# Two-layer hybrid block: retention, Fourier and pooling branches with adaptive normalization

A Trainium2 kernel in Tile, and a series of changes to it. Each change is traced through the code, then its result is given.

Each of two layers normalizes and modulates the tokens, runs retention, Fourier and pooling branches, merges them under sigmoid gates and projects the sum back onto a residual. `stream` walks weight blocks in chunks of two K tiles: it loads four chunks ahead on `nc.sync`, splits each into a high and a low F32R part two chunks ahead, and issues three matmuls per product through `mm3`. Small work is woven between the products: `mix` emits branch steps by an estimated clock, and `bg` builds the gates and the second layer's adaptive shifts and gains with vector work. Intermediates share the single tag `g` of the 40-slot pool `gp`, while PSUM is divided into five `acc` and three `mx` banks. Tile generates the semaphores and slot waits, and `manual_schedule` keeps the tensor engine in code order.

## The inputs

The reference program's inputs, by name, type and shape:

~~~text
x: float32 [1, 256, 2048]
c: float32 [1, 2048]
ctx: float32 [1, 256, 2048]
c_ctx: float32 [2048]
w_ada: float32 [2, 2048, 6144]
b_ada: float32 [2, 6144]
norm_g: float32 [2, 2048]
w_in: float32 [2, 2048, 12288]
w_fourier: float32 [2, 4, 128, 128]
w_pool: float32 [2, 4, 128, 128]
pool_scale: float32 [2, 512]
ret_decay_logit: float32 [2, 2, 8]
w_up_fourier: float32 [2, 512, 2048]
w_up_pool: float32 [2, 512, 2048]
w_up_ret: float32 [2, 1024, 2048]
w_out: float32 [2, 2048, 2048]
final_norm_g: float32 [2048]
~~~

## The kernel

This version passes the check below. Parts that the changes do not touch are left out, as marked.

~~~python
import math
from collections import deque
from contextlib import ExitStack
import numpy as np
import concourse.bass as bass
import concourse.tile as tile
from concourse import mybir
from concourse._compat import with_exitstack
F32 = mybir.dt.float32
F32R = mybir.dt.float32r
BF16 = mybir.dt.bfloat16
AF = mybir.ActivationFunctionType
ALU = mybir.AluOpType
AX = mybir.AxisListType
PSUM = bass.MemoryType.PSUM
P = 128
D = 2048
KT = D // P
DEPTH = 2
NTOK = 512
SEQ = 256
HEADS = 8
DK = 128
EPS = 1e-6
QSCALE = DK ** -0.5
C_FX, C_FG, C_PX, C_PG = 0, 512, 1024, 1536
C_Q, C_K, C_V, C_RG, C_MG = 2048, 3072, 4096, 5120, 6144
V_BADA = 0
V_G = V_BADA + DEPTH * 48
V_PS = V_G + DEPTH * KT
V_C = V_PS + DEPTH * 4
V_LG = V_C + KT * 2
V_N = V_LG + DEPTH * 16
@with_exitstack
def hybrid_kernel(ctx: ExitStack, tc: tile.TileContext, a: dict, out: bass.AP):
    nc = tc.nc
    V, S, T, G = nc.vector, nc.scalar, nc.tensor, nc.gpsimd
    n_name = [0]
    def nm(s):
        n_name[0] += 1
        return f"{s}_{n_name[0]}"
    const = ctx.enter_context(tc.tile_pool(name="const", bufs=1))
    st = ctx.enter_context(tc.tile_pool(name="st", bufs=1))
    hm = ctx.enter_context(tc.tile_pool(name="hm", bufs=2 * KT))
    sm = ctx.enter_context(tc.tile_pool(name="sm", bufs=8))
    accp = ctx.enter_context(tc.tile_pool(name="accp", bufs=5, space=PSUM))
    mxp = ctx.enter_context(tc.tile_pool(name="mxp", bufs=3, space=PSUM))
    def acc():
        return accp.tile([P, 512], F32, tag="acc", name=nm("acc"))
    def mx():
        return mxp.tile([P, 512], F32, tag="mx", name=nm("mx"))
    def gen(dtype=F32):
        return gp.tile([P, 512], dtype, tag="g", name=nm("g"))
    def hmt(dtype=F32R):
        return hm.tile([P, 512], dtype, tag="hm", name=nm("hm"))
    ident = const.tile([P, P], F32, name="ident")
    vec = const.tile([P, V_N], F32, name="vec")
    nc.sync.dma_start(out=vec, in_=a["vecs"])
    nc.gpsimd.dma_start(out=ident, in_=a["c_ident"])
    cw = const.tile([P, 4], F32, name="cw")
    nc.gpsimd.dma_start(out=cw, in_=a["c_w"])
    ones = const.tile([P, P], F32, name="ones")
    V.memset(ones, 1.0)
    ones_r = const.tile([P, P], F32R, name="ones_r")
    S.activation(ones_r, ones, AF.Copy)
    epst = const.tile([P, 1], F32, name="epst")
    V.memset(epst, EPS)
    sc = const.tile([P, KT, 2], F32, name="sc")
    S.activation(sc.rearrange("p k s -> p (k s)"), vec[:, V_C:V_C + 2 * KT], AF.Silu)
    b1 = const.tile([P, DEPTH, KT], F32, name="b1")
# ... lines 71 to 73 left out
    lg = const.tile([P, DEPTH, 2, 8], F32, name="lg")
    wst = const.tile([P, DEPTH, 2, 2, 8], F32, name="wst")
    def decay_constants():
        nlg = DEPTH * 16
        lgx = vec[:, V_LG:V_LG + nlg]
        lgf = lg.rearrange("p l d h -> p (l d h)")
        def tiny(name):
            return sm.tile([P, nlg], F32, tag="tiny", name=nm(name))
        t_abs, t_e, t_d, t_s, t_s2, t_p = (tiny("t") for _ in range(6))
        V.tensor_scalar(t_abs, lgx, -1.0, None, op0=ALU.mult)
        V.tensor_tensor(t_abs, t_abs, lgx, op=ALU.max)
        yield
        S.activation(t_e, t_abs, AF.Exp, scale=-1.0)
        yield
        V.tensor_scalar(t_d, t_e, 2.0, None, op0=ALU.add)
        V.reciprocal(t_d, t_d)
        yield
        V.tensor_tensor(t_s, t_e, t_d, op=ALU.mult)
        yield
        V.tensor_tensor(t_s2, t_s, t_s, op=ALU.mult)
        yield
        V.tensor_scalar(t_p, t_s2, 2.0 / 17.0, 2.0 / 15.0, op0=ALU.mult, op1=ALU.add)
        for c in (13, 11, 9, 7, 5, 3, 1):
            V.tensor_tensor(t_p, t_p, t_s2, op=ALU.mult)
            yield
            V.tensor_scalar(t_p, t_p, 2.0 / c, None, op0=ALU.add)
            yield
        V.tensor_tensor(t_p, t_p, t_s, op=ALU.mult)
        yield
        V.tensor_scalar(lgf, lgx, 0.0, None, op0=ALU.min)
        V.tensor_tensor(lgf, lgf, t_p, op=ALU.subtract)
        yield
        for l in range(DEPTH):
            for t in range(2):
                for d in range(2):
                    V.tensor_scalar(wst[:, l, t, d, :], lg[:, l, d, :], cw[:, 2 * t + d:2 * t + d + 1], None, op0=ALU.mult)
        wstf = wst.rearrange("p l t d h -> p (l t d h)")
        S.activation(wstf, wstf, AF.Exp)
        yield
        V.tensor_scalar(wstf, wstf, QSCALE, None, op0=ALU.mult)
    gs = [const.tile([P, KT, 2], F32, name=f"gs{l}") for l in range(DEPTH)]
    sh = [const.tile([P, KT, 2], F32, name=f"sh{l}") for l in range(DEPTH)]
    def mm3(ps, A, B, first, last):
        (ah, al), (bh, bl) = A, B
        T.matmul(ps, ah, bh, start=first, stop=False)
        T.matmul(ps, ah, bl, start=False, stop=False)
        T.matmul(ps, al, bh, start=False, stop=last)
    def wview(name, l, c0, width):
        return a[name][l].rearrange("(k p) c -> p k c", p=P)[:, :, c0:c0 + width]
    bg = deque()
    class Steps:
        def __init__(self):
            self.q, self.now, self.free, self.pace = deque(), 0.0, 0.0, 1.0
        def append(self, fn, gap=2.0, after=5.0):
            self.q.append((fn, gap, self.now + after))
        def passed(self, us):
            self.now += us
            while self.q and self.now >= max(self.free, self.q[0][2]):
                fn, gap, ready = self.q.popleft()
                self.free = max(self.free, ready) + gap * self.pace
                fn()
        def flush(self):
            while self.q:
                self.q.popleft()[0]()
    mix = Steps()
    class Block:
        def __init__(self, wsrc, nkt, width, units, act, done, before=None, keep=None):
            self.wsrc, self.nkt, self.width, self.units, self.act, self.done = wsrc, nkt, width, units, act, done
            self.before, self.keep = before, keep
            self.ps = None
        def load(self, k0):
            if self.keep and self.keep[k0] is not None:
                return None
            raw = st.tile([P, 2, 512], F32, tag="raw", bufs=4, name=nm("raw"))
            nc.sync.dma_start(out=raw[:, :, 0:self.width], in_=self.wsrc[:, k0:k0 + 2, :])
            return raw
        def split(self, k0, raw):
            if raw is None:
                return self.keep[k0]
            if self.keep is None:
                hi = st.tile([P, 2, 512], F32R, tag="whi", bufs=3, name=nm("whi"))
                lo = st.tile([P, 2, 512], F32R, tag="wlo", bufs=3, name=nm("wlo"))
                w = self.width
                S.activation(hi[:, :, 0:w], raw[:, :, 0:w], AF.Copy)
                V.tensor_tensor(lo[:, :, 0:w], raw[:, :, 0:w], hi[:, :, 0:w].bitcast(F32), op=ALU.subtract)
                return [(hi[:, kk, :], lo[:, kk, :]) for kk in range(2)]
            parts = []
            for kk in range(2):
                hi, lo = hmt(), gen(F32R)
                S.activation(hi, raw[:, kk, :], AF.Copy)
                V.tensor_tensor(lo, raw[:, kk, :], hi.bitcast(F32), op=ALU.subtract)
                parts.append((hi, lo))
            self.keep[k0] = parts
            return parts
        def products(self, k0, w):
            last = k0 + 2 == self.nkt
            if k0 == 0:
                if self.before:
                    self.before()
                self.ps = [None] * len(self.units)
            for u, (kind, c0, t0, n) in enumerate(self.units):
                if k0 == 0:
                    self.ps[u] = acc()
                ps = self.ps[u][:, 0:n]
                for kk in range(2):
                    kt = k0 + kk
                    wh, wl = w[kk]
                    if kind == "T":
                        mm3(ps, self.act(kt, t0, P), (wh[:, c0:c0 + n], wl[:, c0:c0 + n]), kt == 0, last and kk == 1)
                    else:
                        mm3(ps, (wh[:, c0:c0 + P], wl[:, c0:c0 + P]), self.act(kt, t0, n), kt == 0, last and kk == 1)
                if last:
                    self.done(u, self.ps[u])
                mix.passed(6 * n / 2400)
    def stream(blocks):
        chunks = [(b, k0) for b in blocks for k0 in range(0, b.nkt, 2)]
        n = len(chunks)
        raws, parts = {}, {}
        def ahead(i):
            if i < n:
                raws[i] = chunks[i][0].load(chunks[i][1])
        def prepare(i):
            if i < n:
                parts[i] = chunks[i][0].split(chunks[i][1], raws.pop(i))
        for i in range(4):
            ahead(i)
        for i in range(2):
            prepare(i)
        yield
        for i in range(n):
            prepare(i + 2)
            ahead(i + 4)
            chunks[i][0].products(chunks[i][1], parts.pop(i))
            if i > 5 and i % 8 in (1, 3, 5, 6, 7) and bg:
                bg.popleft()()
    h = [None] * KT
    with tc.tile_pool(name="start", bufs=1) as sp:
        sc32 = sp.tile([P, KT, 32], F32, tag="sc32", name="sc32")
        V.memset(sc32, 0.0)
        V.tensor_copy(sc32[:, :, 0:2], sc)
        wada = a["w_ada"][0].rearrange("(k p) c -> p k c", p=P)
        NF = 3
        width = 512 + NF * P
        wa, w0, wsp = {}, {}, []
        def load_ada(kb):
            for q in range(4):
                n = 2 * kb + (q == 3)
                tag, bufs = (("raw", 4) if n % 3 < 2 else ("bgraw", 2)) if q in (0, 3) else (("whi", 3), ("wlo", 3))[q - 1]
                w = st.tile([P, 2, 512], F32, tag=tag, bufs=bufs, name=nm("wa")).rearrange("p a (k i c) -> p (a k) i c", i=2, c=P)
                for i in range(2):
                    nc.sync.dma_start(out=w[:, :, i, :], in_=wada[:, 4 * q:4 * q + 4, i * D + kb * P:i * D + (kb + 1) * P])
                wa[kb, q] = w
        def load_first(kb):
            raw = sp.tile([P, 2, width], F32, tag="w0", bufs=2, name=nm("w0"))
            nc.sync.dma_start(out=raw[:, :, 0:512], in_=wview("w_in", 0, C_V, 512)[:, kb:kb + 2, :])
            nc.sync.dma_start(out=raw[:, :, 512:], in_=wview("w_in", 0, C_RG, NF * P)[:, kb:kb + 2, :])
            w0[kb], w0[kb + 1] = raw[:, 0, :], raw[:, 1, :]
        def first_products(kb, units):
            (whi, wlo), (hh, hl) = wsp[kb], h[kb]
            first, last = kb == 0, kb == KT - 1
            for u in units:
                if u < 4:
                    ts_ = slice(u * P, (u + 1) * P)
                    mm3(v0_acc[u], (hh[:, ts_], hl[:, ts_]), (whi[:, 0:512], wlo[:, 0:512]), first, last)
                else:
                    cs_ = slice(512 + (u - 4) * P, 512 + (u - 3) * P)
                    mm3(rg_acc[u - 4], (whi[:, cs_], wlo[:, cs_]), h[kb], first, last)
        def ada(kb):
            both = mx()
            ps = both[:, 0:2 * P]
            for kt in range(KT):
                g4 = kt % 4
                T.matmul(ps[32 * g4:32 * g4 + 32, :], sc32[:, kt, :], wa[kb, kt // 4][:, kt % 4, :, :].rearrange("p i c -> p (i c)"),
                         start=kt < 4, stop=kt >= KT - 4, tile_position=(0, 32 * g4))
            asb = sp.tile([P, 2 * P], F32, tag="asb", bufs=2, name=nm("asb"))
            V.tensor_copy(asb, ps)
            return both[:, 2 * P:], asb
        decays = decay_constants()
        xn = []
        for t in range(4):
            src = a["ctx"] if t < 2 else a["x"]
            xt = [hmt(F32) for _ in range(4)]
            for j in range(4):
                nc.sync.dma_start(out=xt[j], in_=src[0, (t % 2) * P:(t % 2 + 1) * P, 512 * j:512 * j + 512])
            xn.append(xt)
        load_ada(0)
        load_first(0)
        load_ada(1)
        xnT = sp.tile([P, KT, 512], F32, tag="xnT", name="xnT")
        def normalize(t):
            ss = sm.tile([P, 4], F32, tag="sst", name=nm("ss"))
            for j in range(4):
                junk = sp.tile([P, 512], BF16, tag="junk", bufs=2, name=nm("junk"))
                S.activation(junk, xn[t][j], AF.Square, accum_out=ss[:, j:j + 1])
            rs = sm.tile([P, 1], F32, tag="rs", name=nm("rs"))
            V.tensor_reduce(rs, ss, axis=AX.X, op=ALU.add)
            S.activation(rs, rs, AF.Sqrt, scale=1.0 / D, bias=epst)
            V.reciprocal(rs, rs)
            for j in range(4):
                V.tensor_scalar(xn[t][j], xn[t][j], rs, None, op0=ALU.mult)
        def transposed_in(t):
            for q4 in range(4):
                pt = mx() if q4 % 2 else acc()
                for i in range(4):
                    T.transpose(pt[:, i * P:(i + 1) * P], xn[t][q4][:, i * P:(i + 1) * P], ident)
                eng = V.tensor_copy if q4 == 1 else S.copy
                eng(xnT[:, 4 * q4:4 * q4 + 4, t * P:(t + 1) * P], pt.rearrange("p (k c) -> p k c", k=4))
        for t in range(5):
            if t < 4:
                normalize(t)
            if t:
                transposed_in(t - 1)
        started = ada(0)
        v0_acc = [acc() for _ in range(4)]
        rg_acc = [acc(), mx(), mx()]
        for kb in range(KT):
            if kb % 2 == 0 and kb + 2 < KT:
                load_first(kb + 2)
            if kb + 2 < KT:
                load_ada(kb + 2)
            pst, asb = started if kb == 0 else ada(kb)
            if kb:
                first_products(kb - 1, range(2))
            for i in range(2):
                T.transpose(pst[:, i * P:(i + 1) * P], asb[:, i * P:(i + 1) * P], ident)
            red = sm.tile([P, 2, 2], F32, tag="red", name=nm("red"))
            V.tensor_reduce(red, pst.rearrange("p (i g r) -> p i r g", i=2, g=4)[:, :, 0:2, :], axis=AX.X, op=ALU.add)
            V.tensor_scalar(sh[0][:, kb, :], red[:, 0, :], vec[:, V_BADA + kb:V_BADA + kb + 1], None, op0=ALU.add)
            V.tensor_scalar(gs[0][:, kb, :], red[:, 1, :], b1[:, 0, kb:kb + 1], vec[:, V_G + kb:V_G + kb + 1], op0=ALU.add, op1=ALU.mult)
            h32 = sp.tile([P, 512], F32, tag="h32", bufs=2, name=nm("h32"))
            for s in range(2):
                V.tensor_scalar(h32[:, s * SEQ:(s + 1) * SEQ], xnT[:, kb, s * SEQ:(s + 1) * SEQ],
                                gs[0][:, kb, s:s + 1], sh[0][:, kb, s:s + 1], op0=ALU.mult, op1=ALU.add)
            hh, hl = hmt(), hmt()
            S.activation(hh, h32, AF.Copy)
            V.tensor_tensor(hl, h32, hh.bitcast(F32), op=ALU.subtract)
            h[kb] = (hh, hl)
            whi = sp.tile([P, width], F32R, tag="w0h", bufs=3, name=nm("w0h"))
            wlo = sp.tile([P, width], F32R, tag="w0l", bufs=3, name=nm("w0l"))
            S.activation(whi, w0[kb], AF.Copy)
            V.tensor_tensor(wlo, w0[kb], whi.bitcast(F32), op=ALU.subtract)
            wsp.append((whi, wlo))
            if kb:
                first_products(kb - 1, range(2, 4 + NF))
            for _ in range(2):
                next(decays, None)
        first_products(KT - 1, range(4 + NF))
        for _ in decays:
            pass
    gp = ctx.enter_context(tc.tile_pool(name="gp", bufs=40))
    g = gen
    def split(src, n=512, new=gen):
        if n <= 256:
            both = new(F32R)
            hh, hl = both[:, 0:256], both[:, 256:]
        else:
            hh, hl = new(F32R), new(F32R)
        S.activation(hh[:, 0:n], src[:, 0:n], AF.Copy)
        V.tensor_tensor(hl[:, 0:n], src[:, 0:n], hh[:, 0:n].bitcast(F32), op=ALU.subtract)
        return hh, hl
    gates = {}
    def bg_chunk(l, cols, vecs, finish):
        accs, raws = {}, {}
        todo = [(ci, c0, k0) for ci, c0 in enumerate(cols) for k0 in range(0, KT, 2)]
        def load(i):
            if i < len(todo):
                _, c0, k0 = todo[i]
                raws[i] = st.tile([P, 2, 512], F32, tag="bgraw", bufs=2, name=nm("bgraw"))
                nc.gpsimd.dma_start(out=raws[i], in_=wview("w_ada", l, c0, 512)[:, k0:k0 + 2, :])
        def unit(i):
            ci, _, k0 = todo[i]
            def run():
                if i == 0:
                    load(0)
                load(i + 1)
                raw = raws.pop(i)
                for kk in range(2):
                    for v in vecs:
                        s = sc[:, k0 + kk, v:v + 1]
                        if k0 + kk == 0:
                            accs[ci, v] = st.tile([P, 512], F32, tag="bga", bufs=4, name=nm("bga"))
                            V.tensor_scalar(accs[ci, v], raw[:, kk, :], s, None, op0=ALU.mult)
                        else:
                            V.scalar_tensor_tensor(accs[ci, v], raw[:, kk, :], s, accs[ci, v], op0=ALU.mult, op1=ALU.add)
            return run
        bg.extend(unit(i) for i in range(len(todo)))
        bg.append(lambda: None)
        bg.append(lambda: mix.append(lambda: finish(accs)))
    def bg_gate(l, j, vecs):
        c0 = 2 * D + 512 * j
        def finish(accs):
            bt = g()
            nc.gpsimd.dma_start(out=bt, in_=a["b_ada"][l, c0:c0 + 512].partition_broadcast(P))
            parts = {v: split(accs[0, v]) for v in vecs}
            def total(v):
                ps = mx()
                for i, part in enumerate(parts[v]):
                    T.matmul(ps, ones_r, part, start=i == 0, stop=i == 1)
                gt = g()
                V.tensor_tensor(gt, ps, bt, op=ALU.add)
                gates[l, v, j] = gt
            for v in vecs:
                mix.append(lambda v=v: total(v))
        bg_chunk(l, [c0], vecs, finish)
    def bg_mod(l, j):
        def finish(accs):
            ps = mx()
            for i in range(2):
                for v in range(2):
                    q = 2 * i + v
                    T.matmul(ps[32 * q:32 * q + 32, :], ones[:, 0:32], accs[i, v], start=True, stop=True, tile_position=(0, 32 * q))
            sb = g()
            S.copy(sb, ps)
            def spread():
                pt = mx()
                for i in range(4):
                    T.transpose(pt[:, i * P:(i + 1) * P], sb[:, i * P:(i + 1) * P], ident)
                vw = pt.rearrange("p (k i v r) -> p k i v r", k=4, i=2, v=2)
                ks = slice(4 * j, 4 * j + 4)
                o = V_BADA + 48 * l + 4 * j
                V.tensor_tensor(sh[l][:, ks, :], vw[:, :, 0, :, 0], vec[:, o:o + 4].unsqueeze(2).to_broadcast([P, 4, 2]), op=ALU.add)
                V.tensor_tensor(gs[l][:, ks, :], vw[:, :, 1, :, 0], b1[:, l, ks].unsqueeze(2).to_broadcast([P, 4, 2]), op=ALU.add)
                og = V_G + KT * l + 4 * j
                V.tensor_tensor(gs[l][:, ks, :], gs[l][:, ks, :], vec[:, og:og + 4].unsqueeze(2).to_broadcast([P, 4, 2]), op=ALU.mult)
            mix.append(spread)
        bg_chunk(l, [512 * j, D + 512 * j], (0, 1), finish)
    xres, h1 = {}, {}
    def layer(l):
        last = l == DEPTH - 1
        tok0, ntok = (0, NTOK) if not last else (SEQ, SEQ)
        seqs = (0, 1) if not last else (1,)
        tiles = (0, 1, 2, 3) if not last else (2, 3)
        blocks = []
        def hact(kt, t0, n):
            if l == 0:
                return tuple(x[:, t0:t0 + n] for x in h[kt])
            s, o = divmod(t0, SEQ)
            return tuple(x[:, o:o + n] for x in h1[kt, s])
        def flat(tiles_):
            return lambda kt, t0, n: tuple(x[:, t0:t0 + n] for x in tiles_[kt])
        def tblock(c0, tls, done):
            blocks.append(Block(wview("w_in", l, c0, 512), KT, 512, [("T", 0, t * P, 512) for t in tls], hact, lambda u, ps: done(tls[u], ps)))
        def fblock(c0, n, done):
            blocks.append(Block(wview("w_in", l, c0, n * P), KT, n * P, [("F", i * P, tok0, ntok) for i in range(n)], hact, done))
        def start_at_block(fn):
            i = len(blocks)
            def attach():
                old = blocks[i].before
                blocks[i].before = (lambda: (old(), fn())) if old else fn
            later.append(attach)
        later = []
        def blocks_pace(i):
            later.append(lambda: setattr(blocks[i], "before", lambda: setattr(mix, "pace", 0.65)))
        def silu(ps):
            o = g()
            S.activation(o[:, 0:ntok], ps[:, 0:ntok], AF.Silu)
            return o
        def evac(ps):
            o = g()
            S.copy(o, ps)
            return o
        cst = {}
        def retention_constants():
            for n in ("rope", "dpos", "dneg", "dcr"):
                cst[n] = g()
                nc.gpsimd.dma_start(out=cst[n], in_=a["c_" + n])
        rope_r = {}
        def rope_a(src, t):
            rope4 = cst["rope"].rearrange("p (t k c) -> p t k c", t=2, k=2)
            o, r2 = src[t], g()
            pv = o.rearrange("p (h f x c) -> p h f x c", h=4, f=2, x=2)
            rv = r2.rearrange("p (h f x c) -> p h f x c", h=4, f=2, x=2)
            sv = rope4[:, t - 2, 1, :].rearrange("p (f x c) -> p f x c", f=2, x=2)
            for x in range(2):
                G.tensor_tensor(rv[:, :, :, x, :], pv[:, :, :, 1 - x, :], sv[:, :, x, :].unsqueeze(1).to_broadcast([P, 4, 2, 32]), op=ALU.mult)
            rope_r[t] = r2
        def rope_b(src, t):
            rope4 = cst["rope"].rearrange("p (t k c) -> p t k c", t=2, k=2)
            o = src[t]
            ov = o.rearrange("p (h c) -> p h c", h=4)
            V.tensor_tensor(ov, ov, rope4[:, t - 2, 0, :].unsqueeze(1).to_broadcast([P, 4, P]), op=ALU.mult)
            V.tensor_tensor(o, o, rope_r.pop(t), op=ALU.add)
        silu_r, o_r, y_r = {}, {}, {}
        def gated(hd):
            if hd in silu_r and hd in o_r:
                yt, sr = o_r.pop(hd), silu_r.pop(hd)
                def product():
                    V.tensor_tensor(yt[:, 0:ntok], yt[:, 0:ntok], sr[:, 0:ntok], op=ALU.mult)
                def parts():
                    y_r[hd] = split(yt, ntok)
                mix.append(product, gap=0.8, after=0)
                mix.append(parts, gap=0.8, after=0)
        class Half:
            def __init__(self, half):
                self.half = half
                self.v, self.k, self.q = {}, {}, {}
                self.kT, self.qT, self.st, self.dec, self.at = {}, {}, {}, {}, {}
                self.osb, self.sq = {}, {}
            def v_done(self, t, ps):
                self.v[t] = evac(ps)
# ... lines 474 to 515 left out
            def heads_T(self, src, tls, dst, hd):
                n = len(tls) * P
                pt = mx()
                for i, t in enumerate(tls):
                    T.transpose(pt[:, i * P:(i + 1) * P], src[t][:, hd * P:(hd + 1) * P], ident)
                dst[hd] = g()
                S.copy(dst[hd][:, 0:n], pt[:, 0:n])
            def decayed(self, d):
                self.kd = []
                for t in range(2):
                    o = g()
                    V.tensor_tensor(o.rearrange("p (h c) -> p h c", h=4), self.k[t].rearrange("p (h c) -> p h c", h=4),
                                    wst[:, l, t, d, 4 * self.half:4 * self.half + 4].unsqueeze(2).to_broadcast([P, 4, P]), op=ALU.mult)
                    self.kd.append(o)
            def state(self, d):
                ps = mx()
                for hh in range(4):
                    c = slice(hh * P, (hh + 1) * P)
                    for t in range(2):
                        T.matmul(ps[:, c], self.kd[t][:, c], self.v[t][:, c], start=t == 0, stop=t == 1)
                self.st[d] = evac(ps)
            def decays_a(self, hh):
                hd = 4 * self.half + hh
                lf, lb = lg[:, l, 0, hd:hd + 1], lg[:, l, 1, hd:hd + 1]
                E, qd = g(), g()
                V.tensor_scalar(E, cst["dpos"], lf, None, op0=ALU.mult)
                V.scalar_tensor_tensor(E, cst["dneg"], lb, E, op0=ALU.mult, op1=ALU.add)
                S.activation(qd[:, 0:SEQ], cst["dcr"][:, 0:SEQ], AF.Exp, scale=lf)
                S.activation(qd[:, SEQ:], cst["dcr"][:, SEQ:], AF.Exp, scale=lb)
                S.activation(E, E, AF.Exp)
                self.dec[hh] = E, qd
            def decays_b(self, hh):
                E, qd = self.dec[hh]
                for jt in range(2):
                    dd = E[:, jt * 384:jt * 384 + P]
                    G.tensor_tensor(dd, dd, ident, op=ALU.add)
                q0 = SEQ - tok0
                qv = self.qT[hh][:, q0:q0 + SEQ]
                qd3 = qd.rearrange("p (d i) -> p d i", d=2)
                G.tensor_tensor(qd3, qd3, qv.unsqueeze(1).to_broadcast([P, 2, SEQ]), op=ALU.mult)
            def scores(self, hh):
                E = self.dec[hh][0]
                for s in seqs:
                    ps = mx()
                    qs = self.qT[hh][:, s * SEQ - tok0:s * SEQ - tok0 + SEQ]
                    for jt in range(2):
                        k0 = s * SEQ + jt * P
                        T.matmul(ps[:, jt * SEQ:(jt + 1) * SEQ], self.kT[hh][:, k0:k0 + P], qs, start=True, stop=True)
                    self.at[hh, s] = g()
                    V.scalar_tensor_tensor(self.at[hh, s], ps, QSCALE, E, op0=ALU.mult, op1=ALU.mult)
            def attend(self, hh):
                c = slice(hh * P, (hh + 1) * P)
                qd = self.dec.pop(hh)[1]
                po = mx()
                for s in seqs:
                    o = po[:, s * SEQ - tok0:s * SEQ - tok0 + SEQ]
                    at = self.at.pop((hh, s))
                    for jt in range(2):
# ... lines 574 to 580 left out
            def squares(self, hh):
                osb, o2 = self.osb[hh]
                G.tensor_tensor(o2[:, 0:ntok], osb[:, 0:ntok], osb[:, 0:ntok], op=ALU.mult)
                self.sq[hh] = split(o2, ntok)
            def norm_a(self, hh):
                o2 = self.osb[hh][1]
                pm = mx()
                for i, part in enumerate(self.sq.pop(hh)):
                    T.matmul(pm[:, 0:ntok], ones_r, part[:, 0:ntok], start=i == 0, stop=i == 1)
                S.activation(o2[:, 0:ntok], pm[:, 0:ntok], AF.Sqrt, scale=1.0 / DK, bias=epst)
            def norm_b(self, hh):
                osb, o2 = self.osb.pop(hh)
                V.reciprocal(o2[:, 0:ntok], o2[:, 0:ntok])
                V.tensor_tensor(osb[:, 0:ntok], osb[:, 0:ntok], o2[:, 0:ntok], op=ALU.mult)
                hd = 4 * self.half + hh
                o_r[hd] = osb
                gated(hd)
        def rg_done(hd, ps):
            silu_r[hd] = silu(ps)
            gated(hd)
        halves = [Half(0), Half(1)]
        start_at_block(retention_constants)
        if last:
            blocks_pace(len(blocks) + 2)
        for i, hf in enumerate(halves):
            if last:
                tblock(C_Q + 512 * i, tiles, hf.q_done)
                tblock(C_V + 512 * i, (0, 1, 2, 3), hf.v_done)
                tblock(C_K + 512 * i, (0, 1, 2, 3), hf.k_done)
            else:
                if i:
                    tblock(C_V + 512 * i, (0, 1, 2, 3), hf.v_done)
                tblock(C_K + 512 * i, (0, 1, 2, 3), hf.k_done)
                tblock(C_Q + 512 * i, tiles, hf.q_done)
        hd = 0 if last else len(rg_acc)
        while hd < HEADS:
            n = min(4, HEADS - hd)
# ... lines 618 to 620 left out
        def branch(b, wname, nkt, y, first):
            gt = {}
            for j in range(4):
                def gate_done(i, ps, j=j):
                    o = g()
                    S.activation(o[:, 0:ntok], ps[:, 0:ntok], AF.Sigmoid)
                    gt[j, i] = o
                def up_done(i, ps, j=j):
                    o, d = gt.pop((j, i)), 4 * j + i
                    V.tensor_tensor(o[:, 0:ntok], ps[:, 0:ntok], o[:, 0:ntok], op=ALU.mult)
                    if first:
                        merged[d] = o
                    else:
                        G.tensor_tensor(merged[d][:, 0:ntok], merged[d][:, 0:ntok], o[:, 0:ntok], op=ALU.add)
                if j == 1 and b == (2 if last else 0):
                    start_at_block(lambda: [bg_gate(l, jj, seqs) for jj in range(4)])
                fblock(C_MG + b * D + 512 * j, 4, gate_done)
                blocks.append(Block(wview(wname, l, 512 * j, 512), nkt, 512, [("F", i * P, 0, ntok) for i in range(4)],
                                    lambda kt, t0, n: tuple(x[:, t0:t0 + n] for x in y[kt]), up_done, before=mix.flush if j == 0 else None))
        branch(2, "w_up_ret", 8, y_r, True)
        ufx, silu_f, y_f = {}, {}, {}
        ft = {}
        def fourier_constants():
            for n in ("wf", "ccsc", "cs"):
                ft[n] = g()
            nc.gpsimd.dma_start(out=ft["wf"].rearrange("p (g c) -> p g c", g=4), in_=a["w_fourier"][l].rearrange("g p c -> p g c"))
            nc.gpsimd.dma_start(out=ft["ccsc"][:, 0:2 * P], in_=a["c_ccsc"])
            nc.gpsimd.dma_start(out=ft["cs"].rearrange("p (t c) -> p t c", t=2), in_=a["c_cs"].rearrange("t p c -> p t c"))
        def fx_done(t, ps):
            ufx[t] = evac(ps)
        def channel_maps():
            wf, ccsc = ft.pop("wf"), ft.pop("ccsc")
            for i in range(2):
                ps = mx()
                T.matmul(ps, ccsc[:, i * P:(i + 1) * P], wf, start=True, stop=True)
                ft["c", i] = evac(ps)
        def positions(gi):
            ps = mx()
            for s in seqs:
                o = ps[:, s * SEQ - tok0:s * SEQ - tok0 + SEQ]
                for jt in range(2):
                    T.matmul(o, ufx[2 * s + jt][:, gi * P:(gi + 1) * P], ft["cs"][:, jt * SEQ:(jt + 1) * SEQ], start=jt == 0, stop=jt == 1)
            ft["z", gi] = g()
            S.copy(ft["z", gi][:, 0:ntok], ps[:, 0:ntok])
# ... lines 665 to 677 left out
        def mirrored(gi):
            y, y3, b3 = ft.pop(("y", gi))
            V.tensor_tensor(y3[:, :, P + 1:], y3[:, :, P - 1:0:-1], b3[:, :, ::-1], op=ALU.subtract)
            V.tensor_tensor(y3[:, :, 1:P], y3[:, :, 1:P], b3, op=ALU.add)
            yt = silu_f.pop(gi)
            V.tensor_tensor(yt[:, 0:ntok], y[:, 0:ntok], yt[:, 0:ntok], op=ALU.mult)
            y_f[gi] = split(yt, ntok)
        def fg_done(i, ps):
            silu_f[i] = silu(ps)
            if i == 3:
                for n in range(6):
                    if n < 4:
                        mix.append(lambda n=n: positions(n))
                    if 1 <= n < 5:
                        mix.append(lambda n=n: channels(n - 1))
                    if n > 1:
                        mix.append(lambda n=n: mirrored(n - 2), gap=1.0)
        start_at_block(fourier_constants)
        tblock(C_FX, tiles, fx_done)
        start_at_block(lambda: mix.append(channel_maps))
        fblock(C_FG, 4, fg_done)
        branch(0, "w_up_fourier", 4, y_f, False)
        upx, silu_p, y_p = {}, {}, {}
        pc = {}
        def pool_constants():
            pc["w"] = g()
            nc.gpsimd.dma_start(out=pc["w"].rearrange("p (g c) -> p g c", g=4), in_=a["w_pool"][l].rearrange("g p c -> p g c"))
        def pool_matrix(gi):
            if gi < 4:
                raw, pc[gi] = g(), g(F32R)
                nc.gpsimd.dma_start(out=raw, in_=a["c_pool"][gi])
                S.activation(pc[gi], raw, AF.Copy)
                pc["n", gi] = g()
                for s in seqs:
                    nc.gpsimd.dma_start(out=pc["n", gi][:, s * SEQ - tok0:s * SEQ - tok0 + SEQ], in_=a["c_cnt"][gi].partition_broadcast(P))
        def px_done(t, ps):
            hi, lo = g(F32R), g(F32R)
            S.activation(hi, ps, AF.Copy)
            V.tensor_tensor(lo, ps, hi.bitcast(F32), op=ALU.subtract)
            upx[t] = hi, lo
        def windows(gi):
            pool_matrix(gi + 1)
            pmat, cnt = pc.pop(gi), pc.pop(("n", gi))
            ps = mx()
            for s in seqs:
                o = ps[:, s * SEQ - tok0:s * SEQ - tok0 + SEQ]
                for jt in range(2):
                    for i, part in enumerate(upx[2 * s + jt]):
                        T.matmul(o, part[:, gi * P:(gi + 1) * P], pmat[:, jt * SEQ:(jt + 1) * SEQ], start=jt + i == 0, stop=jt + i == 2)
            V.tensor_tensor(cnt[:, 0:ntok], ps[:, 0:ntok], cnt[:, 0:ntok], op=ALU.mult)
            pc["p", gi] = cnt
        def pooled(gi):
            po = mx()
            T.matmul(po[:, 0:ntok], pc["w"][:, gi * P:(gi + 1) * P], pc.pop(("p", gi))[:, 0:ntok], start=True, stop=True)
            yt = silu_p.pop(gi)
            o = V_PS + 4 * l + gi
            V.scalar_tensor_tensor(yt[:, 0:ntok], po[:, 0:ntok], vec[:, o:o + 1], yt[:, 0:ntok], op0=ALU.mult, op1=ALU.mult)
            y_p[gi] = split(yt, ntok)
        def pg_done(i, ps):
            silu_p[i] = silu(ps)
            if i == 3:
                for n in range(5):
                    if n < 4:
                        mix.append(lambda n=n: windows(n))
                    if n:
                        mix.append(lambda n=n: pooled(n - 1))
        tblock(C_PX, tiles, px_done)
        start_at_block(lambda: (pool_constants(), pool_matrix(0)))
        fblock(C_PG, 4, pg_done)
        branch(1, "w_up_pool", 4, y_p, False)
        m, sst, rs = {}, {}, {}
        def split_merged(d):
            m[d] = split(merged.pop(d), ntok, hmt)
        def out_start():
            while bg:
                bg.popleft()()
            mix.flush()
            for d in range(KT):
                split_merged(d)
        def projected(j, t, ps):
            if l == 0:
                xin = xins.pop((j, t))
            else:
                xin = xres[t, j]
            xo = g()
            V.tensor_tensor(xo, ps, gates[l, t // 2, j], op=ALU.mult)
            V.tensor_tensor(xo, xo, xin, op=ALU.add)
            if j == 0:
                sst[t] = sm.tile([P, 4], F32, tag="sst", name=nm("sst"))
            junk = g()
            S.activation(junk, xo, AF.Square, accum_out=sst[t][:, j:j + 1])
            if j == 3:
                r = sm.tile([P, 1], F32, tag="rs", name=nm("rs"))
# ... lines 771 to 774 left out
            return xo
        def project(j, tls, done, before=None, keep=None):
            blocks.append(Block(wview("w_out", l, 512 * j, 512), KT, 512, [("T", 0, t * P - tok0, 512) for t in tls],
                                flat(m), lambda u, ps: done(j, tls[u], ps), before, keep))
        if last:
            xg, fgs = {}, {}
            def final_gains():
                for j in range(4):
                    fgs[j] = g()
                    nc.gpsimd.dma_start(out=fgs[j], in_=a["final_norm_g"][512 * j:512 * j + 512].partition_broadcast(P))
# ... lines 785 to 801 left out
        else:
            xins, xn_, xT = {}, {}, {}
            def transposed(j, s, c2):
                o = g()
                pt = mx()
                for c in range(2):
                    for t in range(2):
                        cc = 2 * c2 + c
                        T.transpose(pt[:, (2 * c + t) * P:(2 * c + t + 1) * P], xn_[2 * s + t, j][:, cc * P:(cc + 1) * P], ident)
                S.copy(o, pt)
                xT[s, 2 * j + c2] = o
            def row_scale(s):
                ps = mx()
                for t in range(2):
                    rb = g()[:, 0:P]
                    V.tensor_scalar(rb, ones, rs[2 * s + t], None, op0=ALU.mult)
                    T.matmul(ps[:, t * P:(t + 1) * P], rb, ident, start=True, stop=True)
                xT[s] = g()
                S.copy(xT[s][:, 0:SEQ], ps[:, 0:SEQ])
                xts[s, 0] = scaled(s, 0)
            def scaled(s, kt):
                xt = xT[s, kt // 2][:, (kt % 2) * SEQ:(kt % 2 + 1) * SEQ]
                G.tensor_tensor(xt, xt, xT[s][:, 0:SEQ], op=ALU.mult)
                return xt
            def next_h(s, kt):
                if kt + 1 < KT:
                    xts[s, kt + 1] = scaled(s, kt + 1)
                xt = xts.pop((s, kt))
                S.activation(xt, xt, AF.Identity, scale=gs[1][:, kt, s:s + 1], bias=sh[1][:, kt, s:s + 1])
                h1[kt, s] = split(xt, SEQ, hmt)
            xts = {}
            def load_x(j, tls):
                for t in tls:
                    xins[j, t] = g()
                    src = a["ctx"] if t < 2 else a["x"]
                    nc.gpsimd.dma_start(out=xins[j, t], in_=src[0, (t % 2) * P:(t % 2 + 1) * P, 512 * j:512 * j + 512])
# ... lines 838 to 913 left out
_DIRECT = ["x", "ctx", "w_ada", "b_ada", "w_in", "w_fourier", "w_pool", "w_up_fourier", "w_up_pool", "w_up_ret", "w_out", "final_norm_g"]
def kernel(**inputs):
# ... lines 916 to 918 left out
    def cols(v):
        return [np.ascontiguousarray(r.reshape(-1, P).T) for r in v]
    vecs = np.concatenate(
        cols(i["b_ada"]) + cols(i["norm_g"]) + cols(i["pool_scale"])
        + [np.stack([i["c_ctx"].reshape(KT, P).T, i["c"][0].reshape(KT, P).T], axis=2).reshape(P, 2 * KT)]
        + [np.broadcast_to(i["ret_decay_logit"].reshape(1, -1), (P, DEPTH * 16))],
        axis=1,
# ... lines 926 to 928 left out
    arrays.update(_constants())
    nc = _bacc.Bacc("TRN2", target_bir_lowering=False, num_devices=1)
    feed, aps = {}, {}
    for name, v in arrays.items():
        feed[f"in_{name}_dram"] = v
        aps[name] = nc.dram_tensor(f"in_{name}_dram", v.shape, mybir.dt.from_np(v.dtype), kind="ExternalInput").ap()
    o = nc.dram_tensor("out_0_dram", (1, SEQ, D), F32, kind="ExternalOutput").ap()
    with tile.TileContext(nc) as tc:
        with tc.manual_schedule(engines={mybir.EngineType.PE}):
            hybrid_kernel(tc, aps, o)
    r = _run(nc, [feed], core_ids=[0])
    return r.results[0]["out_0_dram"]
~~~

## The check

Each version is built for the chip and then run in the instruction-level simulator with its race detector on. The run must end, and the outputs must be finite and agree with the reference within bounds. A version can fail by a data race (a PSUM bank conflict among them), a semaphore race, a deadlock, NaN or inf, wrong values, a read of memory that it has not written, or a refusal by the build. The simulator fills memory that was never written with NaN and refuses most reads of bytes that still belong to an earlier tile. Tile gives a tile its slot at its first write; tiles of one tag take their slots in the order in which the code first writes them, while other ready work may be reordered; a deadlock over slots is found when the kernel is built.

## Change 1, to the kernel above

~~~diff
--- before.py
+++ after.py
@@ -113,11 +113,12 @@
         V.tensor_scalar(wstf, wstf, QSCALE, None, op0=ALU.mult)
     gs = [const.tile([P, KT, 2], F32, name=f"gs{l}") for l in range(DEPTH)]
     sh = [const.tile([P, KT, 2], F32, name=f"sh{l}") for l in range(DEPTH)]
+    at = {}
     def mm3(ps, A, B, first, last):
         (ah, al), (bh, bl) = A, B
         T.matmul(ps, ah, bh, start=first, stop=False)
         T.matmul(ps, ah, bl, start=False, stop=False)
-        T.matmul(ps, al, bh, start=False, stop=last)
+        at["product"] = T.matmul(ps, al, bh, start=False, stop=last)
     def wview(name, l, c0, width):
         return a[name][l].rearrange("(k p) c -> p k c", p=P)[:, :, c0:c0 + width]
     bg = deque()
@@ -339,7 +340,11 @@
             if i < len(todo):
                 _, c0, k0 = todo[i]
                 raws[i] = st.tile([P, 2, 512], F32, tag="bgraw", bufs=2, name=nm("bgraw"))
-                nc.gpsimd.dma_start(out=raws[i], in_=wview("w_ada", l, c0, 512)[:, k0:k0 + 2, :])
+                dma = nc.sync.dma_start(out=raws[i], in_=wview("w_ada", l, c0, 512)[:, k0:k0 + 2, :])
+                if "background" not in at:
+                    at["background"] = dma
+                    tc.add_manual_dep(dma.ins, at["product"].ins.name, mybir.DependencyInfo(mybir.DependencyClass.Sync, mybir.DependencyReason.DATA),
+                                      reason="not before the first products")
         def unit(i):
             ci, _, k0 = todo[i]
             def run():
@@ -698,25 +703,28 @@
         fblock(C_FG, 4, fg_done)
         branch(0, "w_up_fourier", 4, y_f, False)
         upx, silu_p, y_p = {}, {}, {}
-        pc = {}
+        pc, ahead_ = {}, 3 if last else 2
         def pool_constants():
             pc["w"] = g()
             nc.gpsimd.dma_start(out=pc["w"].rearrange("p (g c) -> p g c", g=4), in_=a["w_pool"][l].rearrange("g p c -> p g c"))
         def pool_matrix(gi):
             if gi < 4:
-                raw, pc[gi] = g(), g(F32R)
-                nc.gpsimd.dma_start(out=raw, in_=a["c_pool"][gi])
-                S.activation(pc[gi], raw, AF.Copy)
-                pc["n", gi] = g()
-                for s in seqs:
-                    nc.gpsimd.dma_start(out=pc["n", gi][:, s * SEQ - tok0:s * SEQ - tok0 + SEQ], in_=a["c_cnt"][gi].partition_broadcast(P))
+                pc[gi] = g(F32R)
+                nc.gpsimd.dma_start(out=pc[gi], in_=a["c_pool"][gi].bitcast(F32R))
+                if not last or gi % 2 == 0:
+                    cnt = g()
+                    for i in range(2):
+                        nc.gpsimd.dma_start(out=cnt[:, i * SEQ:(i + 1) * SEQ], in_=a["c_cnt"][gi + i if last else gi].partition_broadcast(P))
+                    pc["n", gi] = cnt[:, 0:ntok]
+                    if last:
+                        pc["n", gi + 1] = cnt[:, SEQ:]
         def px_done(t, ps):
             hi, lo = g(F32R), g(F32R)
             S.activation(hi, ps, AF.Copy)
             V.tensor_tensor(lo, ps, hi.bitcast(F32), op=ALU.subtract)
             upx[t] = hi, lo
         def windows(gi):
-            pool_matrix(gi + 1)
+            pool_matrix(gi + ahead_)
             pmat, cnt = pc.pop(gi), pc.pop(("n", gi))
             ps = mx()
             for s in seqs:
@@ -724,11 +732,11 @@
                 for jt in range(2):
                     for i, part in enumerate(upx[2 * s + jt]):
                         T.matmul(o, part[:, gi * P:(gi + 1) * P], pmat[:, jt * SEQ:(jt + 1) * SEQ], start=jt + i == 0, stop=jt + i == 2)
-            V.tensor_tensor(cnt[:, 0:ntok], ps[:, 0:ntok], cnt[:, 0:ntok], op=ALU.mult)
+            V.tensor_tensor(cnt, ps[:, 0:ntok], cnt, op=ALU.mult)
             pc["p", gi] = cnt
         def pooled(gi):
             po = mx()
-            T.matmul(po[:, 0:ntok], pc["w"][:, gi * P:(gi + 1) * P], pc.pop(("p", gi))[:, 0:ntok], start=True, stop=True)
+            T.matmul(po[:, 0:ntok], pc["w"][:, gi * P:(gi + 1) * P], pc.pop(("p", gi)), start=True, stop=True)
             yt = silu_p.pop(gi)
             o = V_PS + 4 * l + gi
             V.scalar_tensor_tensor(yt[:, 0:ntok], po[:, 0:ntok], vec[:, o:o + 1], yt[:, 0:ntok], op0=ALU.mult, op1=ALU.mult)
@@ -742,7 +750,7 @@
                     if n:
                         mix.append(lambda n=n: pooled(n - 1))
         tblock(C_PX, tiles, px_done)
-        start_at_block(lambda: (pool_constants(), pool_matrix(0)))
+        start_at_block(lambda: (pool_constants(), [pool_matrix(gi) for gi in range(ahead_)]))
         fblock(C_PG, 4, pg_done)
         branch(1, "w_up_pool", 4, y_p, False)
         m, sst, rs = {}, {}, {}
~~~

The change moves background `w_ada` loads to `nc.sync` with a manual dependency on the first, loads `c_pool` straight into F32R tiles, pairs last-layer counts in one tile, and fetches pool matrices two or three ahead. Two things are to be checked: whether `gp`'s 40 slots hold the tiles `pool_matrix` writes ahead until `windows` frees some, and whether the manual dependency orders the first `bgraw` load after `at["product"]` without a cycle.

In the last layer `tiles` is `(2, 3)`. When the block `C_PG` begins, `gp` holds eight `xres[t, j]` tiles, sixteen `merged[d]`, four `gates` and four `hi`/`lo` tiles of `upx`: 32. The gates are finished because their 40 `bg` entries need 64 of the 100 chunks since branch 2's second gate block. `start_at_block` then writes `pc["w"]`, `pc[0]`, `pc[1]`, `pc[2]` and two `cnt` tiles: 38. Two `silu` calls make 40, and unit 2's `o = g()` has no slot.

The next slot is freed by the matmuls of `windows(0)`, the last readers of `pc[0]`. `pg_done` appends that step with `after=5.0`, and each unit passes 0.64, so it follows the next block's whole first chunk. That chunk needs four `acc` banks. Of five, two still hold units 2 and 3 of `C_PG`, so its fourth unit waits for `silu`. The tensor engine keeps code order, so `windows(0)` stays behind that unit, and the circle is closed.

The manual dependency names an `mm3` matmul already emitted that reads nothing from `bgraw`; it adds no cycle.

Verdict: it deadlocks.

Result: the version deadlocked.

~~~text
DeadlockException: Deadlock detected!
Tile g_2820_17486 (needed by I-17487, InstActivation from kernel.py::434) is waiting for a slot of tag 'g' of pool 'gp' (bufs=40); all of that tag's slots are held by g_1633_10096, g_1636_10108, g_1683_10398, g_1685_10409, g_1731_10698, g_1733_10709, g_1771_10886, g_1774_10901, g_2275_13822, g_2276_13830, g_2277_13838, g_2278_13846, g_2329_14221, g_2330_14229, g_2331_14237, g_2332_14245, g_2387_14632, g_2388_14640, g_2389_14648, g_2390_14656, g_2392_14661, g_2442_15039, g_2443_15047, g_2444_15055, g_2445_15063, g_2470_15213, g_2551_15673, g_2649_16286, g_2780_17216, g_2781_17217, g_2782_17226, [cut]
[cut]
~~~

## Change 2, to the kernel above

~~~diff
--- before.py
+++ after.py
@@ -204,7 +204,7 @@
             prepare(i + 2)
             ahead(i + 4)
             chunks[i][0].products(chunks[i][1], parts.pop(i))
-            if i > 5 and i % 8 in (1, 3, 5, 6, 7) and bg:
+            if i % 8 in (1, 3, 5, 6, 7) and bg:
                 bg.popleft()()
     h = [None] * KT
     with tc.tile_pool(name="start", bufs=1) as sp:
@@ -216,13 +216,13 @@
         width = 512 + NF * P
         wa, w0, wsp = {}, {}, []
         def load_ada(kb):
-            for q in range(4):
-                n = 2 * kb + (q == 3)
-                tag, bufs = (("raw", 4) if n % 3 < 2 else ("bgraw", 2)) if q in (0, 3) else (("whi", 3), ("wlo", 3))[q - 1]
-                w = st.tile([P, 2, 512], F32, tag=tag, bufs=bufs, name=nm("wa")).rearrange("p a (k i c) -> p (a k) i c", i=2, c=P)
-                for i in range(2):
-                    nc.sync.dma_start(out=w[:, :, i, :], in_=wada[:, 4 * q:4 * q + 4, i * D + kb * P:i * D + (kb + 1) * P])
-                wa[kb, q] = w
+            for i in range(2):
+                for q in range(2):
+                    n = 2 * kb + (i if q else 0)
+                    tag, bufs = (("raw", 4) if n % 3 < 2 else ("bgraw", 2)) if i == q else (("whi", 3) if i else ("wlo", 3))
+                    w = st.tile([P, 2, 512], F32, tag=tag, bufs=bufs, name=nm("wa")).rearrange("p a (b c) -> p (a b) c", c=P)
+                    nc.sync.dma_start(out=w, in_=wada[:, 8 * q:8 * q + 8, i * D + kb * P:i * D + (kb + 1) * P])
+                    wa[kb, i, q] = w
         def load_first(kb):
             raw = sp.tile([P, 2, width], F32, tag="w0", bufs=2, name=nm("w0"))
             nc.sync.dma_start(out=raw[:, :, 0:512], in_=wview("w_in", 0, C_V, 512)[:, kb:kb + 2, :])
@@ -241,14 +241,16 @@
         def ada(kb):
             both = mx()
             ps = both[:, 0:2 * P]
-            for kt in range(KT):
-                g4 = kt % 4
-                T.matmul(ps[32 * g4:32 * g4 + 32, :], sc32[:, kt, :], wa[kb, kt // 4][:, kt % 4, :, :].rearrange("p i c -> p (i c)"),
-                         start=kt < 4, stop=kt >= KT - 4, tile_position=(0, 32 * g4))
+            for i in range(2):
+                for kt in range(KT):
+                    g4 = kt % 4
+                    T.matmul(ps[32 * g4:32 * g4 + 32, i * P:(i + 1) * P], sc32[:, kt, :], wa[kb, i, kt // 8][:, kt % 8, :],
+                             start=kt < 4, stop=kt >= KT - 4, tile_position=(0, 32 * g4))
             asb = sp.tile([P, 2 * P], F32, tag="asb", bufs=2, name=nm("asb"))
             V.tensor_copy(asb, ps)
             return both[:, 2 * P:], asb
         decays = decay_constants()
+        load_ada(0)
         xn = []
         for t in range(4):
             src = a["ctx"] if t < 2 else a["x"]
@@ -278,12 +280,12 @@
                     T.transpose(pt[:, i * P:(i + 1) * P], xn[t][q4][:, i * P:(i + 1) * P], ident)
                 eng = V.tensor_copy if q4 == 1 else S.copy
                 eng(xnT[:, 4 * q4:4 * q4 + 4, t * P:(t + 1) * P], pt.rearrange("p (k c) -> p k c", k=4))
+        started = ada(0)
         for t in range(5):
             if t < 4:
                 normalize(t)
             if t:
                 transposed_in(t - 1)
-        started = ada(0)
         v0_acc = [acc() for _ in range(4)]
         rg_acc = [acc(), mx(), mx()]
         for kb in range(KT):
@@ -934,7 +936,7 @@
         aps[name] = nc.dram_tensor(f"in_{name}_dram", v.shape, mybir.dt.from_np(v.dtype), kind="ExternalInput").ap()
     o = nc.dram_tensor("out_0_dram", (1, SEQ, D), F32, kind="ExternalOutput").ap()
     with tile.TileContext(nc) as tc:
-        with tc.manual_schedule(engines={mybir.EngineType.PE}):
+        with tc.manual_schedule(engines={mybir.EngineType.PE, }):
             hybrid_kernel(tc, aps, o)
     r = _run(nc, [feed], core_ids=[0])
     return r.results[0]["out_0_dram"]
~~~

The change lays `load_ada` tiles out by output half, gives `ada` one accumulation pass per half, adds an earlier `load_ada(0)` call, moves `ada(0)` before the transposes, and starts background work sooner. Two things are to be checked: whether the `raw`, `bgraw`, `whi` and `wlo` slots accommodate both `load_ada(0)` calls and those following, and whether the second pass's `start` flags leave the first half's sums in `ps` intact.

Each `load_ada(kb)` writes one `whi`, one `wlo` and two tiles numbered `2 * kb` and `2 * kb + 1`, every third number going to `bgraw` and the others to `raw`. The loop calls `load_ada(kb + 2)` before `ada(kb)`, so three blocks are live: six consecutive numbers give four `raw` and two `bgraw`, beside three `whi` and three `wlo`. That equals the slots. The second `load_ada(0)` replaces every `wa[0, i, q]`, so no matmul reads the first call's four tiles. Their slots return once their own DMAs land, and `load_ada(1)` and `load_ada(2)` reuse them.

`both` is one 2 KiB bank, and quadrant `g4` receives `kt` = g4, g4+4, g4+8 and g4+12 in each pass. The tensor engine keeps code order, so columns 0 to 127 are complete before pass 1 starts. The Trainium skill's page "PSUM — Partial Sum Buffer" says that a starting matmul clears written bits over the bank and quadrant, not data. No later matmul adds to columns 0 to 127, and pass 1 accumulates on bits that its own first matmul set. `V.tensor_copy(asb, ps)` reads both finished halves. `started` now keeps one `mx` bank through the transposes, and the other two serve `transposed_in`, whose copies free them. A `bg` entry popped at chunk 1, 3 or 5 may find `bgraw` still held by the opening's tiles, but their readers in `ada` are already emitted.

Verdict: it passes the check.

Result: the version passed the check.

## Change 3, on top of change 2

~~~diff
--- before.py
+++ after.py
@@ -130,7 +130,7 @@
             self.now += us
             while self.q and self.now >= max(self.free, self.q[0][2]):
                 fn, gap, ready = self.q.popleft()
-                self.free = max(self.free, ready) + gap * self.pace
+                self.free = max(self.free, ready) + gap
                 fn()
         def flush(self):
             while self.q:
@@ -258,7 +258,6 @@
             for j in range(4):
                 nc.sync.dma_start(out=xt[j], in_=src[0, (t % 2) * P:(t % 2 + 1) * P, 512 * j:512 * j + 512])
             xn.append(xt)
-        load_ada(0)
         load_first(0)
         load_ada(1)
         xnT = sp.tile([P, KT, 512], F32, tag="xnT", name="xnT")
@@ -322,7 +321,7 @@
         first_products(KT - 1, range(4 + NF))
         for _ in decays:
             pass
-    gp = ctx.enter_context(tc.tile_pool(name="gp", bufs=40))
+    gp = ctx.enter_context(tc.tile_pool(name="gp", bufs=36))
     g = gen
     def split(src, n=512, new=gen):
         if n <= 256:
~~~

The change makes `Steps.passed` ignore `pace`, removes the `load_ada(0)` call after the `xn` loads so that only the earlier one remains, and cuts `gp` from 40 to 36 slots. Two things are to be checked: whether 36 `gp` slots cover every tile live at once, so that no first write waits on a later release, and whether `mix`, with unscaled gaps, still emits each step before its results are consumed.

Layer 0 reaches `C_PG` with sixteen `merged` and eight `upx` tiles. `bg_gate` queues ten entries per `j` from branch 0's second gate block; the 46 chunks through `C_PG` take five per eight, which finishes two `j`, or four `gates` tiles. With `pc["w"]` that is 29.

The tensor engine keeps the order `windows(0)`, `windows(1)`, `pooled(0)`, `windows(2)`, `pooled(1)`, `windows(3)`, `pooled(2)`. Through `pc[2]` and count 2 each slot wait is met by those matmuls or by the copy that ends a `raw` tile. The two `split` tiles of `pooled(0)` take the slots of `pc[2]` and count 1, and the freed `silu` slot goes to the `raw` of `pool_matrix(3)`. Now 29, three `silu`, count 2, two `y_p[0]` tiles and `raw` make 36, so `pc[3]` waits. Count 2 is freed by `pooled(2)`, behind `windows(3)`, which reads `pc[3]`. `raw` is freed by the copy into `pc[3]`. The next `silu` tile needs `split` tiles that follow `pc[3]` in the tag's order. The circle is closed.

Emission order is intact: `pace` is 1.0 in layer 0, and `before=mix.flush` empties the queue before the first up block.

Verdict: it deadlocks.

Result: the version deadlocked.

~~~text
DeadlockException: Deadlock detected!
Tile bgraw_2315_14277 (needed by I-14278, InstDMACopy from kernel.py::343) is waiting for a slot of tag 'bgraw' of pool 'st' (bufs=2); all of that tag's slots are held by bgraw_2309_14240, bgraw_2310_14242.
Tile bga_2311_14244 (needed by I-14245, InstTensorScalarPtr from kernel.py::356) is waiting for a slot of tag 'bga' of pool 'st' (bufs=4); all of that tag's slots are held by bga_1280_8051, bga_1281_8053, bga_1394_8726, bga_1395_8728.
Tile whi_1378_8668 (needed by I-8670, InstActivation from kernel.py::157) is waiting for a slot of tag 'whi' of pool 'st' (bufs=3); all of that tag's slots are held by whi_1346_8499, whi_1357_8550, whi_1371_8621.
[cut]
~~~

## Change 4, on top of change 2

This one passes the check and is taken as given; later changes start from it.

~~~diff
--- before.py
+++ after.py
@@ -123,14 +123,14 @@
     bg = deque()
     class Steps:
         def __init__(self):
-            self.q, self.now, self.free, self.pace = deque(), 0.0, 0.0, 1.0
+            self.q, self.now, self.free = deque(), 0.0, 0.0
         def append(self, fn, gap=2.0, after=5.0):
             self.q.append((fn, gap, self.now + after))
         def passed(self, us):
             self.now += us
             while self.q and self.now >= max(self.free, self.q[0][2]):
                 fn, gap, ready = self.q.popleft()
-                self.free = max(self.free, ready) + gap * self.pace
+                self.free = max(self.free, ready) + gap
                 fn()
         def flush(self):
             while self.q:
@@ -258,7 +258,6 @@
             for j in range(4):
                 nc.sync.dma_start(out=xt[j], in_=src[0, (t % 2) * P:(t % 2 + 1) * P, 512 * j:512 * j + 512])
             xn.append(xt)
-        load_ada(0)
         load_first(0)
         load_ada(1)
         xnT = sp.tile([P, KT, 512], F32, tag="xnT", name="xnT")
@@ -424,8 +423,6 @@
                 blocks[i].before = (lambda: (old(), fn())) if old else fn
             later.append(attach)
         later = []
-        def blocks_pace(i):
-            later.append(lambda: setattr(blocks[i], "before", lambda: setattr(mix, "pace", 0.65)))
         def silu(ps):
             o = g()
             S.activation(o[:, 0:ntok], ps[:, 0:ntok], AF.Silu)
@@ -550,11 +547,11 @@
                 E, qd = self.dec[hh]
                 for jt in range(2):
                     dd = E[:, jt * 384:jt * 384 + P]
-                    G.tensor_tensor(dd, dd, ident, op=ALU.add)
+                    V.tensor_tensor(dd, dd, ident, op=ALU.add)
                 q0 = SEQ - tok0
                 qv = self.qT[hh][:, q0:q0 + SEQ]
                 qd3 = qd.rearrange("p (d i) -> p d i", d=2)
-                G.tensor_tensor(qd3, qd3, qv.unsqueeze(1).to_broadcast([P, 2, SEQ]), op=ALU.mult)
+                V.tensor_tensor(qd3, qd3, qv.unsqueeze(1).to_broadcast([P, 2, SEQ]), op=ALU.mult)
             def scores(self, hh):
                 E = self.dec[hh][0]
                 for s in seqs:
@@ -602,8 +599,6 @@
             gated(hd)
         halves = [Half(0), Half(1)]
         start_at_block(retention_constants)
-        if last:
-            blocks_pace(len(blocks) + 2)
         for i, hf in enumerate(halves):
             if last:
                 tblock(C_Q + 512 * i, tiles, hf.q_done)
@@ -634,7 +629,7 @@
                         merged[d] = o
                     else:
                         G.tensor_tensor(merged[d][:, 0:ntok], merged[d][:, 0:ntok], o[:, 0:ntok], op=ALU.add)
-                if j == 1 and b == (2 if last else 0):
+                if b == 0 and j == 1:
                     start_at_block(lambda: [bg_gate(l, jj, seqs) for jj in range(4)])
                 fblock(C_MG + b * D + 512 * j, 4, gate_done)
                 blocks.append(Block(wview(wname, l, 512 * j, 512), nkt, 512, [("F", i * P, 0, ntok) for i in range(4)],
@@ -936,7 +931,7 @@
         aps[name] = nc.dram_tensor(f"in_{name}_dram", v.shape, mybir.dt.from_np(v.dtype), kind="ExternalInput").ap()
     o = nc.dram_tensor("out_0_dram", (1, SEQ, D), F32, kind="ExternalOutput").ap()
     with tile.TileContext(nc) as tc:
-        with tc.manual_schedule(engines={mybir.EngineType.PE, }):
+        with tc.manual_schedule():
             hybrid_kernel(tc, aps, o)
     r = _run(nc, [feed], core_ids=[0])
     return r.results[0]["out_0_dram"]
~~~

## Change 5, on top of change 4

~~~diff
--- before.py
+++ after.py
@@ -321,7 +321,7 @@
         first_products(KT - 1, range(4 + NF))
         for _ in decays:
             pass
-    gp = ctx.enter_context(tc.tile_pool(name="gp", bufs=40))
+    gp = ctx.enter_context(tc.tile_pool(name="gp", bufs=34))
     g = gen
     def split(src, n=512, new=gen):
         if n <= 256:
@@ -384,7 +384,7 @@
                     q = 2 * i + v
                     T.matmul(ps[32 * q:32 * q + 32, :], ones[:, 0:32], accs[i, v], start=True, stop=True, tile_position=(0, 32 * q))
             sb = g()
-            S.copy(sb, ps)
+            V.tensor_copy(sb, ps)
             def spread():
                 pt = mx()
                 for i in range(4):
~~~

The change reduces the `gp` pool from 40 to 34 slots and makes `bg_mod` copy its PSUM result to `sb` with `V.tensor_copy` instead of `S.copy`. Two things are to be checked: whether 34 `gp` slots suffice in program order at the fullest point of both layers, and whether the vector copy of `ps` follows all four matmuls and precedes the transposes in `spread` without a circular wait.

At `C_PG` in layer 0, `gp` holds sixteen `merged` tiles, eight `upx` tiles and four `gates`: `bg` loses five entries per eight chunks, so the 46 chunks since branch 0's second gate block finish two `j` of ten entries each. `pc["w"]`, `pc[0]` and count 0 make 31, and three `silu` results make 34. The fourth waits until the matmuls of `windows(0)` free `pc[0]`, and takes that slot.

`windows(0)` also calls `pool_matrix(1)`, whose `raw` now finds 34 of 34 held: 28, `pc["w"]`, count 0 and four `silu`. The first of these to be freed is count 0, after the matmul of `pooled(0)`. `pg_done` queues `windows(1)` before `pooled(0)`, and the tensor engine keeps that order. The matmuls of `windows(1)` read `pc[1]`, which `S.activation(pc[gi], raw, AF.Copy)` fills from the `raw` that has no slot. So `raw` waits for count 0, count 0 for `pooled(0)`, that for `windows(1)`, and that for `raw`.

The copy into `sb` adds nothing to this: it reads `ps` after its four matmuls, and `spread` is queued after it. The slot circle alone stops the build.

Verdict: it deadlocks.

Result: the version deadlocked.

~~~text
DeadlockException: Deadlock detected!
Tile g_1352_8526 (needed by I-8528, InstDMACopy from kernel.py::705) is waiting for a slot of tag 'g' of pool 'gp' (bufs=34); all of that tag's slots are held by g_1190_7455, g_1201_7490, g_1277_8045, g_1286_8078, g_1298_8176, g_1299_8177, g_1300_8186, g_1301_8187, g_1302_8196, g_1303_8197, g_1304_8206, g_1305_8207, g_1310_8222, g_1313_8228, g_1342_8473, g_1343_8481, g_1344_8489, g_1345_8497, g_755_4380, g_756_4388, g_757_4396, g_758_4404, g_812_4804, g_813_4812, g_814_4820, g_815_4828, g_865_5218, g_866_5226, g_867_5234, g_868_5242, g_926_5659, g_927_5667, g_928_5675, g_929_5683.
Tile raw_1380_8672 (needed by I-8673, InstDMACopy from kernel.py::148) is waiting for a slot of tag 'raw' of pool 'st' (bufs=4); all of that tag's slots are held by raw_1341_8465, raw_1348_8503, raw_1359_8554, raw_1373_8625.
[cut]
~~~
